# A change to a kernel

A Trainium2 kernel in Tile. Each change is traced through the code before it is run; then its result is given, and at the end why.

## The inputs

From the reference program:

~~~python
D_MODEL = 1024
BATCH = 1
SEQ = 512
DEPTH = 1
CHUNK = 64
Q_BLOCK = 128
MEM_LEN = 256
MIX_WIDTH = D_MODEL
FOX_WIDTH = MIX_WIDTH // 2
FOX_HEAD_DIM = 64
FOX_HEADS = FOX_WIDTH // FOX_HEAD_DIM
GLA_WIDTH = MIX_WIDTH - FOX_WIDTH
GLA_HEADS = 4
GLA_VALUE_DIM = GLA_WIDTH // GLA_HEADS
GLA_KEY_DIM = GLA_VALUE_DIM // 2
GLA_KEY_WIDTH = GLA_HEADS * GLA_KEY_DIM
GLA_GATE_RANK = 16
GLA_TAU = 16.0
XATTN_HEADS = 4
XATTN_HEAD_DIM = D_MODEL // XATTN_HEADS
D_FF = 4 * D_MODEL
EPS = 1e-6
IN_SIZES = (FOX_WIDTH, FOX_WIDTH, FOX_WIDTH, FOX_HEADS,
            GLA_KEY_WIDTH, GLA_KEY_WIDTH, GLA_WIDTH, GLA_GATE_RANK, GLA_WIDTH)
IN_WIDTH = sum(IN_SIZES)
DEPTH_2 = 2
N_A_LAYERS = DEPTH_2 // 2
N_B_LAYERS = DEPTH_2 - N_A_LAYERS
CONV_WIDTH = 31
HEAD_DIM = 64
N_HEADS = D_MODEL // HEAD_DIM
N_KV_HEADS = N_HEADS // 4
GROUP = N_HEADS // N_KV_HEADS
WINDOW = 128
BLOCK = 128
N_BUCKETS = 32
MAX_DISTANCE = 128
D_FF_2 = -(-8 * D_MODEL // (3 * 256)) * 256
NEG_INF = -1e30
def setup_inputs(seed=0):
    out = dict(first_inputs(seed))
    for name, value in second_inputs(seed + 1).items():
        if name != "x":
            out[name + "_2"] = value
    return out
def setup_inputs(seed=0):
    import zlib
    import numpy as np
    out = dict(_drawn_inputs(seed))
    spreads = {}
    factors = {'fox_b_f': 2.769,
     'fox_q_norm_g': 8.0,
     'fox_k_norm_g': 8.0,
     'gla_b_gate': 8.0,
     'gla_out_norm_g': 6.251,
     'norm_xattn_g': 8.0,
     'norm_mem_g': 8.0,
     'xattn_q_norm_g': 8.0,
     'xattn_k_norm_g': 8.0,
     'norm_mlp_g': 3.053,
     'conv_b_pw1_2': 49.09,
     'conv_b_dw_2': 27.128,
     'conv_ln_b_2': 53.76,
     'conv_b_pw2_2': 33.712,
     'norm_kv_2': 28.008,
     'sinks_2': 32.184,
     'norm_ffn_2': 8.0,
     'conv_ln_g_2': 8.0,
     'rel_bias_2': 3.026}
    for name, (base, spread) in spreads.items():
        noise = np.random.default_rng([zlib.crc32(name.encode()), seed]).standard_normal(out[name].shape)
        drawn = base * np.exp(spread * noise) if base else spread * noise
        out[name] = __import__('jax').numpy.asarray(drawn.astype(out[name].dtype))
    for name, factor in factors.items():
        out[name] = (out[name] * factor).astype(out[name].dtype)
    return out
~~~

## The kernel

This version passes the check below. Parts that the changes do not touch are left out, as marked.

~~~python
import math
from contextlib import ExitStack
import numpy as np
import concourse.bass as bass
import concourse.tile as tile
from concourse import bass_utils, mybir
from concourse._compat import with_exitstack
F32 = mybir.dt.float32
F32R = mybir.dt.float32r
BF16 = mybir.dt.bfloat16
I32 = mybir.dt.int32
U8 = mybir.dt.uint8
AF = mybir.ActivationFunctionType
ALU = mybir.AluOpType
AX = mybir.AxisListType
PSUM = bass.MemoryType.PSUM
DRAM = bass.MemoryType.DRAM
P = 128
D = 1024
S = 512
NT = D // P
NB = S // P
M = 256
DFF2 = 2816
NF2 = DFF2 // P
EPS = 1e-6
NEG = -1e30
TAPS = 31
PAD = TAPS - 1
FQ, FK, FV, FF, GQ, GK, GV, GLR, GR = 0, 512, 1024, 1536, 1544, 1800, 2056, 2568, 2584
COLS = {}
_n = 0
for _name, _w in [
    ("g_mix", 8), ("g_xat", 8), ("g_mem", 8), ("g_mlp", 8), ("g_mix0", 8), ("g_mix1", 8),
    ("g_ffn0", 8), ("g_ffn1", 8), ("g_kv", 8), ("g_fin", 8), ("b_pw1", 16), ("b_dw", 8),
    ("ln_g", 8), ("ln_b", 8), ("b_pw2", 8), ("b_gate", 2), ("g_gla", 4), ("g_fq", 1),
    ("g_fk", 1), ("g_xq", 2), ("g_xk", 2), ("b_f", 1), ("sinks", 16), ("w_dw", 8 * TAPS),
    ("rel", 16), ("w_g2", 256),
]:
    COLS[_name] = (_n, _w)
    _n += _w
NCOL = _n
PAIRS = [(t, 4 + t) for t in range(4)] + [(8 + t, 12 + t) for t in range(4)]
HPERM = [h for pair in PAIRS for h in pair]
FBLK = [8, 7, 7]
CUT = [(3, 19)] * 7 + [(10, 24)]
def t5_bucket_onehot():
    max_exact = 16
    d = np.arange(128)
    ratio = np.log(np.maximum(d, 1).astype(np.float32) / np.float32(max_exact)) / np.float32(
        math.log(128 / max_exact))
    large = max_exact + (ratio.astype(np.float32) * np.float32(16)).astype(np.int32)
    b = np.where(d < max_exact, d, np.minimum(large, 31))
    oh = np.zeros((P, 384), np.float32)
    for dd in range(128):
        oh[b[dd], 255 - dd] = 1.0
    neg = np.full((P, 384), NEG, np.float32)
    neg[:, 128:256] = 0.0
    return oh, neg
def shape_constants():
    ident = np.eye(P, dtype=np.float32)
    ones = np.ones((P, P), np.float32)
    q = np.arange(P)
    causal = np.where(q[None, :] <= q[:, None], 0.0, NEG).astype(np.float32)
    glam = ((q[:, None] // 64 == q[None, :] // 64) & (q[:, None] <= q[None, :])).astype(np.float32)
    reset = np.ones((P, S), np.float32)
    reset[:, ::64] = 0.0
    sel = np.zeros((P, 8), np.float32)
    for h in range(8):
# ... lines 70 to 72 left out
        sel[96 + h, h] = 1.0
    oh, neg = t5_bucket_onehot()
    return np.concatenate([ident, ones, causal, glam, reset, sel, oh, neg], axis=1)
KC = {"ident": (0, 128), "ones": (128, 128), "causal": (256, 128), "glam": (384, 128),
      "reset": (512, 512), "sel": (1024, 8), "oh": (1032, 384), "neg": (1416, 384)}
PHASES = ["mix", "xattn", "mlp", "conv", "ffn0", "band", "ffn1"]
def weight_plan(phases):
    r = lambda a, n: list(range(a, a + n))
    fm = lambda w, cols, r0=0, nk=8: ("fm", w, r0, nk, cols)
    tm = lambda w, c0: [("tm", w, 0, 4, r(c0, 512)), ("tm", w, 512, 4, r(c0, 512))]
    plan = []
    for ph in phases:
        if ph == "mix":
            first = r(FF, 8) + [-1] * 24 + r(GLR, 16) + [-1] * 80
            cols = first + r(GK, 256) + r(GQ, 256) + r(GR, 512) + [-1] * 128
            plan += [fm("w_in", cols[i * 256:(i + 1) * 256]) for i in range(5)]
            for c in (GV, FK, FV, FQ):
                plan += tm("w_in", c)
            for c in (0, 512, 1024, 1536) if "xattn" in phases else ():
                plan += tm("xattn_wkv", c)
            plan += [fm("w_out", r(i * 256, 256)) for i in range(4)]
        elif ph == "xattn":
            plan += [fm("xattn_wq", r(i * 256, 256)) for i in range(4)]
            plan += [fm("xattn_wo", r(i * 256, 256)) for i in range(4)]
        elif ph == "mlp":
            for fb in range(4):
                plan += [fm("mlp_w1", r(fb * 1024 + i * 256, 256)) for i in range(4)]
                plan += [fm("mlp_w2", r(i * 256, 256), fb * 1024) for i in range(4)]
        elif ph == "conv":
            plan += [fm("conv_w_pw1_2", r(i * 128, 128) + r(D + i * 128, 128)) for i in range(8)]
            plan += [fm("conv_w_pw2_2", r(i * 256, 256)) for i in range(4)]
        elif ph in ("ffn0", "ffn1"):
            l = int(ph[-1])
# ... lines 106 to 117 left out
def pack_weights(inp, plan):
    out = np.zeros((len(plan), P, 2048), np.float32)
    cache = {}
    def get(w):
        if w not in cache:
            if isinstance(w, tuple):
                cache[w] = np.asarray(inp[w[0]])[w[1]]
            else:
                a = np.asarray(inp[w])
                cache[w] = a[0] if a.ndim == 3 else a
        return cache[w]
    qr = [h * 64 + i for h in HPERM for i in range(64)]
    for u, (kind, w, r0, nk, cols) in enumerate(plan):
# ... lines 131 to 137 left out
def pack_cols(inp):
    c = np.zeros((P, NCOL), np.float32)
    def put(name, a):
        o, w = COLS[name]
        assert a.shape[1] == w, (name, a.shape)
        c[:a.shape[0], o:o + w] = a
    fmv = lambda v: np.asarray(v).reshape(-1, P).T
    A = lambda n: np.asarray(inp[n])
# ... lines 146 to 174 left out
def drive(main, filler):
    due = 0.0
    for want in main:
        due += want
        while due > 0:
            step = next(filler, None)
            if step is None:
                due = 0.0
                break
            due -= step
    return filler
def drain(filler):
    for _ in filler:
        pass
class Builder:
    def __init__(self, ctx, tc, phases, xT, memT, wst, cst, kst, out):
# ... lines 191 to 193 left out
        pool = lambda name, bufs=1, **k: ctx.enter_context(tc.tile_pool(name=name, bufs=bufs, **k))
# ... lines 195 to 202 left out
        self.u_loaded = 0
        self.u_split = 0
        self.u_used = 0
        self.raw, self.spl = {}, {}
        self.n = 0
    def nm(self, s):
        self.n += 1
        return f"{s}_{self.n}"
    def tmp(self, shape=None, dt=F32, name="t"):
        return self.tp.tile(shape or [P, S], dt, tag="t2k", name=self.nm(name))
    def small(self, shape, dt=F32, name="s"):
        return self.sp.tile(shape, dt, tag="small", name=self.nm(name), bufs=24)
    def bank(self, name="ps"):
        return self.pp.tile([P, S], F32, tag="ps", name=self.nm(name))
    def act_quad(self, name, halves=(0, 1)):
        a = {}
        for h in halves:
            for part in "HL":
                t = self.ap_.tile([P, 4, S], F32R, tag="a8", name=self.nm(name + part))
                a["q" + part, h] = t
                for k in range(4):
                    a[part, 4 * h + k] = t[:, k, :]
        return a
    @staticmethod
    def kt(a, part, k):
        return a[part, k]
    def col(self, name, i=0, n=1):
        o, w = COLS[name]
        return self.cst[:, o + i:o + i + n]
    def usize(self, u):
        kind, w, r0, nk, cols = self.plan[u]
        return nk, len(cols)
    def load(self, parts=None, i=0):
        u = self.u_loaded
        if u >= len(self.plan):
            return
        nk, c = self.usize(u)
        n = nk * c
        t = self.wp.tile([P, 2048], F32, tag="raw", name=self.nm("raw"))
        self.nc.sync.dma_start(out=t[:, :n], in_=self.wst[u, :, :n])
        self.raw[u] = t
        self.u_loaded += 1
    def open_unit(self):
        u = self.u_split
        nk, c = self.usize(u)
        H = self.wp.tile([P, 2048], F32R, tag="wH", name=self.nm("wH"))
        L = self.wp.tile([P, 2048], F32R, tag="wL", name=self.nm("wL"))
        view = lambda t: t[:, :nk * c].rearrange("p (k c) -> p k c", c=c)
        self.spl[u] = (view(H), view(L), nk)
        self.u_split += 1
        return H, L
    def split_cols(self, raw, H, L, s):
        self.nc.scalar.copy(H[:, s], raw[:, s])
        self.nc.vector.tensor_tensor(L[:, s], raw[:, s], H[:, s].bitcast(F32), ALU.subtract)
    def split(self):
        u = self.u_split
        if u >= len(self.plan):
            return
        while self.u_loaded <= u:
            self.load()
        nk, c = self.usize(u)
        raw = self.raw.pop(u)
        H, L = self.open_unit()
        self.split_cols(raw, H, L, slice(0, nk * c))
    def unit(self):
        u = self.u_used
        while self.u_split <= u:
            self.split()
        self.u_used += 1
        while self.u_loaded <= u + 2 and self.u_loaded < len(self.plan):
            self.load()
        if self.u_split <= u + 1:
            self.split()
        return self.spl.pop(u)
    def mm3(self, out, aH, aL, bH, bL, start, stop):
        mm = self.nc.tensor.matmul
        mm(out, lhsT=aH, rhs=bH, start=start, stop=False)
        mm(out, lhsT=aH, rhs=bL, start=False, stop=False)
        mm(out, lhsT=aL, rhs=bH, start=False, stop=stop)
    def fm_steps(self, ps, W, ct, x, ks, first, last, n=S):
        H, L, nk = W
        cs = slice(ct * P, (ct + 1) * P)
        for k in ks:
            self.mm3(ps[:, :n], H[:, k, cs], L[:, k, cs], self.kt(x, "H", k)[:, :n],
                     self.kt(x, "L", k)[:, :n], k == first, k == last)
            yield 0.65
    def fm_gen(self, W, ct, x, done):
        nk = W[2]
        ps = self.bank("mm")
        yield from self.fm_steps(ps, W, ct, x, range(nk), 0, nk - 1)
        done(ps)
    def fm(self, W, ct, x):
        out = []
        drain(self.fm_gen(W, ct, x, out.append))
        return out[0]
    def tm_gen(self, x, nb, evac):
        banks = [self.bank("mm") for _ in range(nb)]
        for half in range(2):
            H, L, nk = self.unit()
            for b in range(nb):
                ts = slice(b * P, (b + 1) * P)
                for k in range(4):
                    kk = half * 4 + k
# ... lines 306 to 310 left out
    def kouter(self, x, prepare):
        W = []
        ps = [self.bank("mm") for _ in range(4)]
        for k in range(4):
            prepare(k)
            if not W:
                W = [self.unit(), self.unit()] if self.u_used else self.first_units(2)
            for c in range(4):
                drain(self.fm_steps(ps[c], W[c // 2], c % 2, x, [k], 0, 7))
        for k in range(4, 8):
            prepare(k)
        return ps, lambda c: drain(self.fm_steps(ps[c], W[c // 2], c % 2, x, range(4, 8), 0, 7))
    def newton(self, v, n, out=None):
        nc = self.nc
        y = out if out is not None else self.small([P, n])
        i = self.small([P, n], I32)
        t = self.small([P, n])
        nc.vector.tensor_scalar(i, v.bitcast(I32), 1, None, ALU.arith_shift_right)
        nc.vector.tensor_scalar(y.bitcast(I32), i, -1, 0x5F3759DF, ALU.mult, ALU.add)
        for _ in range(3):
            nc.vector.tensor_tensor(t, y, y, ALU.mult)
            nc.vector.scalar_tensor_tensor(t, t, -0.5, v, ALU.mult, ALU.mult)
            nc.vector.scalar_tensor_tensor(y, t, 1.5, y, ALU.add, ALU.mult)
        return y
    def ssq_add(self, tiles_seen, src, n=S, eng=None):
        nc = self.nc
        if tiles_seen == 0:
            self.ssq = self.sp.tile([P, S], F32, tag="ssq", name=self.nm("ssq"), bufs=2)
            nc.scalar.activation(self.ssq[:, :n], src, AF.Square)
        else:
            q = self.tmp(name="sq")
            nc.scalar.activation(q[:, :n], src, AF.Square)
            (eng or nc.gpsimd).tensor_tensor(self.ssq[:, :n], self.ssq[:, :n], q[:, :n], ALU.add)
    def token_sums(self, src, n=S):
        nb = n // P
        ps = self.bank()
        for j in range(nb):
            self.nc.tensor.matmul(ps[:, j:j + 1], lhsT=src[:, j * P:(j + 1) * P], rhs=self.ones[:, 0:1],
                                  start=True, stop=True)
        return ps[:, :nb]
    def rms_col(self, n=S):
        nc = self.nc
        nb = n // P
        s = self.token_sums(self.ssq, n)
        v = self.small([P, nb])
        nc.vector.tensor_scalar(v, s, 1.0 / D, EPS, ALU.mult, ALU.add)
        r = self.sp.tile([P, nb], F32, tag="rcol", name=self.nm("rcol"), bufs=3)
        self.newton(v, nb, r)
        return r
    def bcast_ps(self, r, nb):
        nc = self.nc
        dg = self.tmp([P, nb, P], name="dg")
        ps = self.bank()
        for j in range(nb):
            nc.vector.tensor_scalar(dg[:, j, :], self.ident, r[:, j:j + 1], None, ALU.mult)
        nc.tensor.matmul(ps[:, :nb * P], lhsT=self.ones, rhs=dg.rearrange("p a b -> p (a b)"), start=True, stop=True)
        return ps
    def bcast(self, r, nb):
        ps = self.bcast_ps(r, nb)
        rb = self.sp.tile([P, S], F32, tag="rbc", name=self.nm("rbc"), bufs=2)
        self.nc.scalar.copy(rb[:, :nb * P], ps[:, :nb * P])
        return rb
    def split_gain(self, x, k, src, gcol, n=S):
        H, L = self.kt(x, "H", k)[:, :n], self.kt(x, "L", k)[:, :n]
        self.nc.scalar.activation(H, src, AF.Copy, scale=gcol)
        self.nc.vector.scalar_tensor_tensor(L, src, gcol, H.bitcast(F32), ALU.mult, ALU.subtract)
    def split_ap(self, H, L, src):
        self.nc.scalar.copy(H, src)
        self.nc.vector.tensor_tensor(L, src, H.bitcast(F32), ALU.subtract)
    def split_plain(self, x, k, src):
        self.split_ap(x["H", k], x["L", k], src)
    def add_h(self, t, ps, bias=None):
        nc = self.nc
        if bias is None:
            nc.vector.tensor_tensor(self.h[:, t, :], ps, self.h[:, t, :], ALU.add)
        else:
            nc.vector.scalar_tensor_tensor(self.h[:, t, :], ps, bias, self.h[:, t, :], ALU.add, ALU.add)
    def finish_h(self, t):
        if t == 0 and self.gnext:
            self.x = self.act_quad("x")
        if self.gnext:
            self.split_gain(self.x, t, self.h[:, t, :], self.col(self.gnext, t))
            self.ssq_add(t, self.h[:, t, :])
        elif self.phases[-1] == "ffn1":
            self.ssq_add(t, self.h[:, t, :], eng=self.nc.vector)
            self.nc.scalar.activation(self.h[:, t, :], self.h[:, t, :], AF.Copy, scale=self.col("g_fin", t))
    def first_units(self, n):
        us = []
        for u in range(n):
            us.append(self.spl.pop(u))
            self.u_used += 1
        return us
    def build(self):
# ... lines 404 to 406 left out
        self.cst = self.cp.tile([P, NCOL], F32, name="cst")
        self.kst = self.cp.tile([P, 512], F32, name="kst")
        self.h = self.hp.tile([P, NT, S], F32, name="h")
        self.ident = self.kst[:, 0:128]
        self.ones = self.kst[:, 128:256]
# ... lines 412 to 416 left out
        for u in range(2):
            raws.append(self.wp.tile([P, 2048], F32, tag="raw", name=self.nm("raw")))
# ... lines 419 to 431 left out
        def prepare(k):
            if k in self.prepared:
                return
            self.prepared.add(k)
            self.finish_h(k)
            if k % 2 == 0:
                for u in range(2):
                    nk, c = self.usize(u)
                    if k < nk:
                        self.split_cols(raws[u], *hl[u], slice(k * c, min(k + 2, nk) * c))
# ... lines 442 to 453 left out
    def final(self):
        nc = self.nc
        if self.phases[-1] == "ffn1":
            r = self.rms_col()
            rb = self.bcast_ps(r, 4)
            for k in range(NT):
                o = self.tmp(name="o")
                nc.vector.tensor_tensor(o, self.h[:, k, :], rb, ALU.mult)
                (nc.sync, nc.scalar)[k % 2].dma_start(out=self.out[:, k, :], in_=o)
        else:
            nc.sync.dma_start(out=self.out, in_=self.h)
    def project(self, y, bias=None, early=None):
        tiles = {}
        units = []
        def finish(t):
            self.add_h(t, tiles[t], None if bias is None else self.col(bias, t))
            self.finish_h(t)
        def pre(ks, n):
            for t in range(n):
                if t % 2 == 0:
                    units.append(self.unit())
                tiles[t] = self.bank("mm")
                yield from self.fm_steps(tiles[t], units[t // 2], t % 2, y, ks, ks[0], None)
        def rest(done_ks):
            ks = [k for k in range(8) if k not in done_ks]
            n = len(tiles)
            for t in range(8):
                if t >= n:
                    if t % 2 == 0:
                        units.append(self.unit())
                    tiles[t] = self.fm(units[t // 2], t % 2, y)
                else:
                    drain(self.fm_steps(tiles[t], units[t // 2], t % 2, y, ks, None, ks[-1]))
                finish(t)
        return pre, rest
    def tm_rows(self, ps, r):
        o = self.tmp(name="row")
        self.nc.scalar.activation(o, ps, AF.Copy, scale=r)
        return o
# ... lines 493 to 508 left out
    def transposes(self, x):
        ps = self.bank().rearrange("p (a b) -> p a b", b=P)
        for t in range(4):
            self.nc.tensor.transpose(ps[:, t, :], x[:, t * P:(t + 1) * P], self.ident)
        return ps
    def logsig(self, ps, bias, n, rows=P):
        nc = self.nc
        a, g = self.tmp(name="lsa")[:rows, :n], self.tmp(name="lsg")[:rows, :n]
        nc.scalar.activation(a, ps, AF.Abs, bias=bias)
        nc.scalar.activation(a, a, AF.Exp, scale=-1.0)
        nc.scalar.activation(a, a, AF.Ln, bias=1.0)
        nc.vector.tensor_scalar(g, ps, bias, 0.0, ALU.add, ALU.min)
        nc.vector.tensor_tensor(g, g, a, ALU.subtract)
        return g
    def ph_mix(self, ph):
        nc, tc = self.nc, self.tc
        p1 = self.scope.enter_context(tc.tile_pool(name="p1", bufs=1))
        gfn, self.gnext = self.gnext, self.gfirst
        E = {}
        sel = p1.tile([P, 8], F32R, name="sel")
# ... lines 529 to 531 left out
        idb, cab = p1.tile([P, P], BF16, name="idb"), p1.tile([P, P], BF16, name="cab")
        nc.vector.tensor_copy(idb, self.ident)
        nc.vector.tensor_copy(cab, self.causal)
        gm = p1.tile([P, P], U8, name="gm")
        nc.vector.tensor_copy(gm, self.glam)
        fv = p1.tile([P, 4, S], F32, name="fv")
        chl = p1.tile([P, S], F32R, name="chl")
        nc.gpsimd.memset(chl.bitcast(F32), 0.0)
        qk, rows = {}, {"fk": [], "fq": []}
        def turn(nm):
            o = self.ap_.tile([P, 4, S], F32, tag="a8", name=self.nm(nm))
            qk[nm] = o
            if nm == "fq":
                gs = self.small([P, 1])
                nc.vector.tensor_scalar(gs, self.col("g_fq"), 0.125, None, ALU.mult)
            else:
                gs = self.col("g_fk")
            for b in range(4):
                ps = self.transposes(rows[nm][b])
                nc.scalar.activation(o[:, :, b * P:(b + 1) * P], ps, AF.Copy, scale=gs)
        with tc.tile_pool(name="pg", bufs=1) as pool:
# ... lines 553 to 557 left out
            def dense():
                yield from put("fk")
                self.head_norm(rows["fk"], 8, 64)
                yield from tm(lambda b, ps: nc.scalar.activation(fv[:, b, :], ps, AF.Copy, scale=r[:, b:b + 1]))
# ... lines 562 to 567 left out
        self.px = self.scope.enter_context(tc.tile_pool(name="px", bufs=1))
        pre, rest = self.project(y)
        def dense2():
            if "xattn" in self.phases:
                yield from self.memory_kv()
            yield from pre(range(4, 8), 3)
# ... lines 574 to 585 left out
        def scores(i):
            h, b = items[i]
            t, j = h // 2, h % 2
            n = (b + 1) * P
            rs, cs = slice(j * 64, j * 64 + 64), slice(j * 64, j * 64 + 40)
            ps = self.bank("fs")
            nc.tensor.matmul(ps[:, :n], lhsT=qk["fq"][rs, t, b * P:n], rhs=qk["fk"][rs, t, :n], start=True, stop=False)
            nc.tensor.matmul(ps[:, :n], lhsT=sel[cs, h:h + 1].to_broadcast([40, P]), rhs=chl[cs, :n],
                             start=False, stop=False)
            nc.tensor.matmul(ps[:, b * P:n], lhsT=idb, rhs=cab, start=False, stop=True)
            probs[i] = self.softmax(ps[:, :n], n)
        def turn(i):
            h, b = items[i]
            n = (b + 1) * P
            ps = self.bank("ft")
            p = probs.pop(i)
            for kb in range(b + 1):
                nc.tensor.transpose(ps[:, kb * P:(kb + 1) * P], p[:, kb * P:(kb + 1) * P], self.ident)
            pt = self.tmp(name="pt")
            (nc.vector.tensor_copy if b == 3 else nc.scalar.copy)(pt[:, :n], ps[:, :n])
            pts[i] = pt
        def values(i):
            h, b = items[i]
            t, j = h // 2, h % 2
            rs = slice(j * 64, j * 64 + 64)
            if t not in po:
                po[t] = self.bank("fo")
            pt = pts.pop(i)
            for kb in range(b + 1):
                nc.tensor.matmul(po[t][rs, b * P:(b + 1) * P], lhsT=fv[:, kb, h * 64:(h + 1) * 64],
                                 rhs=pt[:, kb * P:(kb + 1) * P], start=kb == 0, stop=kb == b)
            if j == 1 and b == 0:
                self.split_plain(y, t, po[t])
# ... lines 619 to 627 left out
    def gla_front(self, pool, chl, E):
        nc = self.nc
        T = lambda shape, name, dt=F32: pool.tile(shape, dt, name=name)
# ... lines 631 to 635 left out
        rb = self.bcast(r, 4)
        more(1)
        W = {}
        def tile_fm(i):
            if i < 4:
                if i >= 2:
                    more(i)
                return ps4[i]
            if i % 2 == 0:
                W[0] = self.unit()
            return self.fm(W[0], i % 2, x)
# ... lines 647 to 649 left out
        def ev_k(t):
            ps = ps4[1 + t]
            gk = self.tmp(name="gk")
            nc.vector.tensor_tensor(gk, ps, rb, ALU.mult)
            gks.append(gk)
# ... lines 655 to 668 left out
        for t in range(2):
# ... lines 670 to 673 left out
            bc.append(pool.tile([P, S], F32, name=f"bc{t}"))
            nc.vector.tensor_tensor_scan(bc[t], reset, g, 0.0, ALU.mult, ALU.add)
        kd, qd = T([P, 2, S], "kd"), T([P, 2, S], "qd")
# ... lines 677 to 708 left out
        gv = self.ap_.tile([P, 4, S], F32, tag="a8", name="gv")
        drain(self.tm_gen(x, 4, lambda b, ps: nc.scalar.activation(gv[:, b, :], ps, AF.Copy, scale=r[:, b:b + 1])))
        E.update(r=r, kd=kd, qd=qd, k2t=k2t, dec=dec, sg=sg, gv=gv)
    def gla_back(self, pool, gm, E):
        nc = self.nc
        kd, qd, k2t, dec, sg, gv = (E[n] for n in ("kd", "qd", "k2t", "dec", "sg", "gv"))
        sprev = self.ap_.tile([P, 2, 8, P], F32, tag="a8", name="sprev")
# ... lines 716 to 718 left out
        def scores(bp, j):
            rs = slice(j * 64, j * 64 + 64)
            att = pool.tile([P, 2, 2, P], F32, tag="att", name=self.nm("att"), bufs=4)
            nc.gpsimd.memset(att, 0.0)
            ps = self.bank().rearrange("p (a t c) -> p a t c", a=2, t=2)
            for a in range(2):
                ts = slice((2 * bp + a) * P, (2 * bp + a + 1) * P)
                for t in range(2):
                    nc.tensor.matmul(ps[:, a, t, :], lhsT=kd[rs, t, ts], rhs=qd[rs, t, ts], start=True, stop=True)
            nc.vector.copy_predicated(att, gm.unsqueeze(1).unsqueeze(1).to_broadcast([P, 2, 2, P]), ps)
            atts[bp, j] = att
# ... lines 730 to 749 left out
        on = []
# ... lines 751 to 781 left out
    def softmax(self, ps, n):
        nc = self.nc
        m, s = self.small([P, 1]), self.small([P, 1])
        nc.vector.reduce_max(m, ps, axis=AX.X, negate=True)
        p = self.tmp(name="p")
        nc.scalar.activation(p[:, :n], ps, AF.Exp, bias=m, accum_out=s)
        nc.vector.reciprocal(s, s)
        nc.vector.tensor_scalar(p[:, :n], p[:, :n], s, None, ALU.mult)
        return p
    def memory_kv(self):
        nc = self.nc
        keep = self.ssq
        raw = []
# ... lines 795 to 799 left out
        for part in "HL":
            t = self.ap_.tile([P, 8, M], F32R, tag="a8", name=self.nm("mx"))
# ... lines 802 to 807 left out
        gqk = self.px.tile([P, 2], F32, name="gqk")
        nc.vector.tensor_tensor(gqk, self.col("g_xq", 0, 2), self.col("g_xk", 0, 2), ALU.mult)
        kx = self.px.tile([P, 8, M], F32, name="kx")
        vx = self.px.tile([P, 2, D], F32, name="vx")
        self.kx, self.vx = kx, vx
        rm = [None]
        def put(rows):
            def ev(b, ps):
                if rm[0] is None:
                    rm[0] = self.rms_col(M)
                rows.append(self.tm_rows(ps, rm[0][:, b:b + 1]))
            return ev
        rows = [[], []]
        def turn(g):
            for b in range(2):
                ps = self.transposes(rows[g][b])
                for j in range(2):
                    nc.scalar.activation(kx[:, 4 * g + j:4 * g + 4:2, b * P:(b + 1) * P], ps[:, j::2, :], AF.Copy,
                                         scale=gqk[:, j:j + 1])
# ... lines 827 to 834 left out
    def ph_xat(self, ph):
# ... lines 836 to 839 left out
        st = {}
        with tc.tile_pool(name="p3", bufs=2) as pool:
            r2 = pool.tile([P, 4], F32, name="r2", bufs=1)
            r16 = pool.tile([P, 4], F32, name="r16", bufs=1)
            qs, rqs = {}, {}
            def queries(hd):
                W = self.unit()
                q = pool.tile([P, 2, S], F32, tag="q", name=self.nm("q"))
# ... lines 848 to 850 left out
                    def done(ps):
                        nc.scalar.copy(q[:, i, :], ps)
                        s = self.tmp(name="xsq")
                        nc.scalar.activation(s, ps, AF.Square)
                        sq.append(s)
# ... lines 856 to 862 left out
            def factors(hd):
                sm = self.token_sums(st[hd])
                v = self.small([P, 4])
                nc.vector.tensor_tensor(v, sm, r2, ALU.mult)
                nc.vector.tensor_scalar(v, v, 1.0 / 256, EPS, ALU.mult, ALU.add)
                rq = pool.tile([P, 4], F32, tag="rq", name=self.nm("rq"))
                self.newton(v, 4, rq)
                nc.vector.tensor_tensor(rq, rq, r16, ALU.mult)
                rqs[hd] = rq
# ... lines 872 to 891 left out
            def turn(hd, bp):
                p = probs.pop((hd, bp))
                ps = self.bank("xt").rearrange("p (k a b) -> p k a b", k=2, a=2)
                for kb in range(2):
                    for j in range(2):
                        nc.tensor.transpose(ps[:, kb, j, :], p[:, j, kb * P:(kb + 1) * P], self.ident)
                pt = self.tmp([P, 2, 2, P], name="xpt")
                (nc.vector.tensor_copy if bp else nc.scalar.copy)(pt, ps)
                pts[hd, bp] = pt.rearrange("p k a b -> p k (a b)")
            def values(hd, bp):
                pt = pts.pop((hd, bp))
                if bp == 0:
                    pos[hd] = [self.bank("xo") for _ in range(2)]
                for dh in range(2):
                    c = hd * 256 + dh * P
                    o = pos[hd][dh][:, bp * 256:(bp + 1) * 256]
                    for kb in range(2):
                        nc.tensor.matmul(o, lhsT=vx[:, kb, c:c + P], rhs=pt[:, kb, :], start=kb == 0, stop=kb == 1)
                    if bp == 1:
                        self.split_plain(y, 2 * hd + dh, pos[hd][dh])
# ... lines 912 to 926 left out
            for hd in range(4):
                f = queries(hd + 1) if hd < 3 else pre(range(6), 3)
                drain(drive(attend(hd), f))
            rest(range(6))
    def ph_mlp(self, ph):
        nc = self.nc
        x = self.x
        rb = None
        for fb in range(4):
            hid = self.act_quad("hid")
            for u in range(4):
                W = self.unit()
                for i in range(2):
                    ps = self.fm(W, i, x)
                    if rb is None:
                        rb = self.rms_late()
                    t = self.tmp(name="u")
                    nc.vector.scalar_tensor_tensor(t, ps, 0.0, rb, ALU.max, ALU.mult)
                    nc.scalar.activation(t, t, AF.Square)
                    self.split_plain(hid, 2 * u + i, t)
            self.down(hid, fb == 3)
    def rms_late(self):
        return self.bcast(self.rms_col(), 4)
    def down(self, hid, last):
        for u in range(4):
            W = self.unit()
            for i in range(2):
                t = 2 * u + i
                self.add_h(t, self.fm(W, i, hid))
                if last:
                    self.finish_h(t)
    def ph_ffn(self, ph):
        nc = self.nc
        x = self.x
        rb = None
        for bi, n in enumerate(FBLK):
            hid = self.act_quad("hid")
            for j in range(n):
                W = self.unit()
                pg = self.fm(W, 0, x)
                if rb is None:
                    rb = self.rms_late()
                g = self.tmp(name="g")
                nc.vector.tensor_tensor(g, pg, rb, ALU.mult)
                nc.scalar.activation(g, g, AF.Silu)
                nc.gpsimd.tensor_tensor(g, g, rb, ALU.mult)
                pu = self.fm(W, 1, x)
                nc.vector.tensor_tensor(g, pu, g, ALU.mult)
                self.split_plain(hid, j, g)
            self.down(hid, bi == 2)
    def ph_con(self, ph):
        nc, tc = self.nc, self.tc
        x = self.x
        st = {}
        with tc.tile_pool(name="pc", bufs=1) as pool:
            neg = pool.tile([P, P], F32, name="neg")
            nc.gpsimd.memset(neg, -1.0 / P)
            ys = [pool.tile([P, S], F32, name=f"cy{t}") for t in range(NT)]
            wd = lambda t, k: self.col("w_dw", t * TAPS + k)
            glus = {}
            psum_of, side = {}, {}
            sums = self.bank("cs")
            def gate(t, pa, pg):
                rb = st["rb"]
                a = self.tmp(name="ca")
                g = self.tmp(name="cg")
                nc.vector.tensor_tensor(g, pg, rb, ALU.mult)
                nc.vector.tensor_tensor(a, pa, rb, ALU.mult)
                nc.scalar.activation(g, g, AF.Sigmoid, bias=self.col("b_pw1", 8 + t))
                glu = pool.tile([P, PAD + S], F32, tag="glu", name=self.nm("glu"), bufs=3)
                nc.gpsimd.memset(glu[:, :PAD], 0.0)
                nc.vector.scalar_tensor_tensor(glu[:, PAD:], a, self.col("b_pw1", t), g, ALU.add, ALU.mult)
                glus[t] = glu
            def taps_pe(t, ks):
                pc = self.bank("pc")
                for i, k in enumerate(ks):
                    dg = pool.tile([P, P], F32, tag="dgw", name=self.nm("dgw"), bufs=6)
                    nc.scalar.activation(dg, self.ident, AF.Copy, scale=wd(t, k))
                    nc.tensor.matmul(pc, lhsT=dg, rhs=glus[t][:, k:k + S], start=i == 0, stop=t < 2 and i == len(ks) - 1)
                psum_of[t] = pc
            def centre(t):
                nc.tensor.matmul(psum_of[t], lhsT=neg, rhs=st["y0"], start=False, stop=True)
            def taps_side(t, kd):
                glu = glus[t]
                y2 = pool.tile([P, S], F32, tag="cyb", name=self.nm("cyb"), bufs=2)
                nc.scalar.activation(y2, glu[:, kd:kd + S], AF.Identity, scale=wd(t, kd), bias=self.col("b_dw", t))
                for k in range(kd + 1, TAPS):
                    pr = pool.tile([P, S], F32, tag="cpr", name=self.nm("cpr"), bufs=3)
                    nc.scalar.activation(pr, glu[:, k:k + S], AF.Copy, scale=wd(t, k))
                    nc.gpsimd.tensor_tensor(y2, y2, pr, ALU.add)
                side[t] = y2
            def taps(t, kp, kd):
                y, glu = ys[t], glus[t]
                y3 = pool.tile([P, S], F32, tag="cyc", name=self.nm("cyc"), bufs=2)
                acc = {0: psum_of[t], 1: None}
                dst = {0: y, 1: y3}
                for n, k in enumerate(range(kp, kd)):
                    c = (n + 1) % 2
                    g = glu[:, k:k + S]
                    if acc[c] is None:
                        nc.vector.tensor_scalar(dst[c], g, wd(t, k), None, ALU.mult)
                    else:
                        nc.vector.scalar_tensor_tensor(dst[c], g, wd(t, k), acc[c], ALU.mult, ALU.add)
                    acc[c] = dst[c]
                nc.gpsimd.tensor_tensor(side[t], side[t], y3, ALU.add)
                nc.vector.tensor_tensor(y, y, side[t], ALU.add)
                if t == 0:
                    st["y0"] = pool.tile([P, S], F32, name="y0")
                    nc.gpsimd.tensor_copy(st["y0"], y)
            def centre_late():
                pm = self.bank("pm")
                nc.tensor.matmul(pm, lhsT=neg, rhs=st["y0"], start=True, stop=True)
                for t in range(2):
                    nc.vector.tensor_tensor(ys[t], ys[t], pm, ALU.add)
            def stats(t):
                q = self.tmp(name="cq")
                nc.scalar.activation(q, ys[t], AF.Square)
                for i, src in enumerate((ys[t], q)):
                    for j in range(4):
                        nc.tensor.matmul(sums[:, 4 * i + j:4 * i + j + 1], lhsT=src[:, j * P:(j + 1) * P],
                                         rhs=self.ones[:, 0:1], start=t == 0 and i == 0 and j == 0,
                                         stop=t == NT - 1 and i == 1 and j == 3)
            cut = lambda t: CUT[t]
            for t in range(NT + 3):
                if t < NT:
                    W = self.unit()
                    pa = self.fm(W, 0, x)
                    if t == 0:
                        st["rb"] = self.rms_late()
                if 0 < t <= NT:
                    taps_pe(t - 1, range(cut(t - 1)[0]))
                    if t > 2:
                        centre(t - 1)
                if t < NT:
                    pg = self.fm(W, 1, x)
                    gate(t, pa, pg)
                    taps_side(t, cut(t)[1])
                if 0 < t <= NT:
                    taps(t - 1, *cut(t - 1))
                if t == 3:
                    centre_late()
                if t > 2:
                    stats(t - 3)
            mv = self.small([P, 8])
            nc.vector.tensor_scalar(mv, sums[:, :8], 1.0 / D, None, ALU.mult)
            v = self.small([P, 4])
            nc.vector.tensor_tensor(v, mv[:, :4], mv[:, :4], ALU.mult)
            nc.vector.tensor_tensor(v, mv[:, 4:], v, ALU.subtract)
            nc.vector.tensor_scalar(v, v, EPS, None, ALU.add)
            rl = self.newton(v, 4)
            nm = self.small([P, 4])
            nc.vector.scalar_tensor_tensor(nm, mv[:, :4], -1.0, rl, ALU.mult, ALU.mult)
            R = self.bcast(rl, 4)
            Q = self.bcast(nm, 4)
            yy = self.act_quad("yc")
            def prepare(t):
                nc.vector.tensor_tensor(ys[t], ys[t], R, ALU.mult)
                (nc.gpsimd if t % 3 == 2 else nc.vector).tensor_tensor(ys[t], ys[t], Q, ALU.add)
                nc.scalar.activation(ys[t], ys[t], AF.Silu, bias=self.col("ln_b", t), scale=self.col("ln_g", t))
                self.split_plain(yy, t, ys[t])
            ps4, more = self.kouter(yy, prepare)
            for t in range(NT):
# ... lines 1089 to 1091 left out
                else:
                    if t % 2 == 0:
                        W = self.unit()
                    ps = self.fm(W, t % 2, yy)
                self.add_h(t, ps, self.col("b_pw2", t))
                self.finish_h(t)
    def rel_table(self):
        nc = self.nc
        oh, ng = self.tmp([P, 384], name="oh"), self.tmp([P, 384], name="ng")
        nc.scalar.dma_start(out=oh, in_=self.kst_d[:, KC["oh"][0]:KC["oh"][0] + 384])
        nc.scalar.dma_start(out=ng, in_=self.kst_d[:, KC["neg"][0]:KC["neg"][0] + 384])
        ps = self.bank()
        o = COLS["rel"][0]
        nc.tensor.matmul(ps[:16, :384], lhsT=self.cst[:32, o:o + 16], rhs=oh[:32, :], start=True, stop=True)
        t = self.tmp([P, 384], name="rt")
        nc.vector.tensor_tensor(t[:16, :], ps[:16, :384], ng[:16, :], ALU.add)
        rel = self.dp.tile([16, P, 384], F32, name="rel")
        nc.scalar.dma_start(out=rel, in_=t[:16, :].unsqueeze(1).to_broadcast([16, P, 384]))
        return bass.AP(rel.tensor, rel.offset + 127, [[383, P], [384 * P, 16], [1, M]])
    def ph_ban(self, ph):
        nc, tc = self.nc, self.tc
        xkv = self.x
        with tc.tile_pool(name="p8", bufs=1) as pool:
            bias = pool.tile([P, 16, M], F32, name="bias")
            kk = pool.tile([P, 2, S], F32, name="kk")
            vv = pool.tile([P, 4, M], F32, name="vv")
            xq = self.act_quad("xq")
            W = self.unit()
            ps = [self.fm(W, i, xkv) for i in range(2)]
            for k in range(NT):
                self.split_gain(xq, k, self.h[:, k, :], self.col("g_mix1", k))
            r = self.rms_col()
            nc.scalar.dma_start(out=bias, in_=self.rel_table())
            H, L, _ = self.unit()
            for b in range(4):
                pv = self.bank("mm")
                ts = slice(b * P, (b + 1) * P)
                for k in range(8):
# ... lines 1130 to 1135 left out
            r8 = pool.tile([P, 4], F32, name="r8")
            nc.vector.tensor_scalar(r8, r, 0.125, None, ALU.mult)
            qs = {}
            def queries(u):
                W = self.unit()
                q = pool.tile([P, 2, S], F32, tag="q", name=self.nm("q"), bufs=2)
                qs[u] = q
                for i in range(2):
                    yield from self.fm_gen(W, i, xq, lambda ps: nc.scalar.copy(q[:, i, :], ps))
# ... lines 1145 to 1148 left out
            def items():
                for u in range(4):
                    for b in range(4):
                        for j in range(2):
                            yield u, b, j
# ... lines 1154 to 1180 left out
            rest(range(4))
    def band_scores(self, st, item, qs, kk, bias, r8):
        nc = self.nc
        u, b, j = item
# ... lines 1185 to 1211 left out
        st["probs"][item] = s
    def band_turn(self, st, item):
        nc = self.nc
        u, b, j = item
        s = st["probs"].pop(item)
        kbs = [1] if b == 0 else [0, 1]
        ps = self.bank("bt").rearrange("p (k a b) -> p k a b", k=2, a=2)
        for kb in kbs:
            for i in range(2):
                nc.tensor.transpose(ps[:, kb, i, :], s[:, i, kb * P:(kb + 1) * P], self.ident)
        pt = self.tmp([P, 2, 2, P], name="bpt")
        (nc.vector.tensor_copy if j else nc.scalar.copy)(pt[:, kbs[0]:], ps[:, kbs[0]:])
        st["pts"][item] = pt.rearrange("p k a b -> p k (a b)")
    def band_values(self, st, item, vv, y):
        nc = self.nc
        u, b, j = item
# ... lines 1228 to 1243 left out
def tile_kernel(ctx, tc, phases, xT, memT, wst, cst, kst, out):
    b = Builder(ctx, tc, phases, xT, memT, wst, cst, kst, out)
    b.scope = ctx.enter_context(ExitStack())
    with tc.manual_schedule(engines={mybir.EngineType.PE}):
        b.build()
def pack(inputs, phases):
    f = np.float32
    fmx = lambda a, n: np.ascontiguousarray(np.asarray(a)[0].T.reshape(NT, P, n).transpose(1, 0, 2))
    return {
        "in_x_dram": fmx(inputs["x"], S),
        "in_mem_dram": fmx(inputs["mem"], M),
        "in_w_dram": pack_weights(inputs, weight_plan(phases)),
        "in_cst_dram": pack_cols(inputs),
        "in_kst_dram": shape_constants(),
    }
def program(arrays, phases):
    import concourse.bacc as bacc
    nc = bacc.Bacc("TRN2", target_bir_lowering=False, num_devices=1)
    args = [nc.dram_tensor(n, a.shape, mybir.dt.from_np(a.dtype), kind="ExternalInput").ap()
            for n, a in arrays.items()]
    args.append(nc.dram_tensor("out_0_dram", (P, NT, S), F32, kind="ExternalOutput").ap())
    with tile.TileContext(nc) as tc:
        tile_kernel(tc, phases, *args)
    return nc
def kernel(**inputs):
    arrays = pack(inputs, PHASES)
    nc = program(arrays, PHASES)
    r = bass_utils.run_bass_kernel_spmd(nc, [arrays], core_ids=[0])
    y = np.asarray(r.results[0]["out_0_dram"])
    return np.ascontiguousarray(y.transpose(2, 1, 0).reshape(1, S, D))
~~~

## The check

Each version is built for the chip and then run in the instruction-level simulator with its race detector on. The run must end, and the outputs must be finite and agree with the reference within bounds. A version can fail by a data race, a semaphore race, a deadlock, NaN or inf, wrong values, a read of memory that it has not written, or a refusal by the build. The simulator fills memory that was never written with NaN and refuses most reads of bytes that still belong to an earlier tile. Tile gives a tile its slot at its first write; tiles of one tag take their slots in the order in which the code first writes them, while other ready work may be reordered; a deadlock over slots is found when the kernel is built.

## Change 1, to the kernel above

~~~diff
--- before.py
+++ after.py
@@ -43,7 +43,7 @@
 PAIRS = [(t, 4 + t) for t in range(4)] + [(8 + t, 12 + t) for t in range(4)]
 HPERM = [h for pair in PAIRS for h in pair]
 FBLK = [8, 7, 7]
-CUT = [(3, 19)] * 7 + [(10, 24)]
+CUT = [(3, 19)] * 7 + [(7, 22)]
 def t5_bucket_onehot():
     max_exact = 16
     d = np.arange(128)
@@ -255,6 +255,10 @@
         self.nc.scalar.copy(H[:, s], raw[:, s])
         self.nc.vector.tensor_tensor(L[:, s], raw[:, s], H[:, s].bitcast(F32), ALU.subtract)
     def split(self):
+        self.split_high()
+        self.split_low()
+    def split_high(self):
+        self.low = None
         u = self.u_split
         if u >= len(self.plan):
             return
@@ -263,15 +267,20 @@
         nk, c = self.usize(u)
         raw = self.raw.pop(u)
         H, L = self.open_unit()
-        self.split_cols(raw, H, L, slice(0, nk * c))
-    def unit(self):
+        n = nk * c
+        self.nc.scalar.copy(H[:, :n], raw[:, :n])
+        self.low = lambda: self.nc.vector.tensor_tensor(L[:, :n], raw[:, :n], H[:, :n].bitcast(F32), ALU.subtract)
+    def split_low(self):
+        if self.low:
+            self.low()
+    def unit(self, ahead=True):
         u = self.u_used
         while self.u_split <= u:
             self.split()
         self.u_used += 1
         while self.u_loaded <= u + 2 and self.u_loaded < len(self.plan):
             self.load()
-        if self.u_split <= u + 1:
+        if ahead and self.u_split <= u + 1:
             self.split()
         return self.spl.pop(u)
     def mm3(self, out, aH, aL, bH, bL, start, stop):
@@ -982,14 +991,13 @@
             neg = pool.tile([P, P], F32, name="neg")
             nc.gpsimd.memset(neg, -1.0 / P)
             ys = [pool.tile([P, S], F32, name=f"cy{t}") for t in range(NT)]
+            y0 = pool.tile([P, S], F32, name="y0")
             wd = lambda t, k: self.col("w_dw", t * TAPS + k)
-            glus = {}
-            psum_of, side = {}, {}
+            glus, psum_of, side, diag = {}, {}, {}, {}
             sums = self.bank("cs")
             def gate(t, pa, pg):
                 rb = st["rb"]
-                a = self.tmp(name="ca")
-                g = self.tmp(name="cg")
+                a, g = self.tmp(name="ca"), self.tmp(name="cg")
                 nc.vector.tensor_tensor(g, pg, rb, ALU.mult)
                 nc.vector.tensor_tensor(a, pa, rb, ALU.mult)
                 nc.scalar.activation(g, g, AF.Sigmoid, bias=self.col("b_pw1", 8 + t))
@@ -997,30 +1005,34 @@
                 nc.gpsimd.memset(glu[:, :PAD], 0.0)
                 nc.vector.scalar_tensor_tensor(glu[:, PAD:], a, self.col("b_pw1", t), g, ALU.add, ALU.mult)
                 glus[t] = glu
+            def diagonals(t, ks):
+                for k in ks:
+                    dg = pool.tile([P, P], F32, tag="dgw", name=self.nm("dgw"), bufs=10)
+                    nc.scalar.activation(dg, self.ident, AF.Copy, scale=wd(t, k))
+                    diag[t, k] = dg
             def taps_pe(t, ks):
-                pc = self.bank("pc")
-                for i, k in enumerate(ks):
-                    dg = pool.tile([P, P], F32, tag="dgw", name=self.nm("dgw"), bufs=6)
-                    nc.scalar.activation(dg, self.ident, AF.Copy, scale=wd(t, k))
-                    nc.tensor.matmul(pc, lhsT=dg, rhs=glus[t][:, k:k + S], start=i == 0, stop=t < 2 and i == len(ks) - 1)
-                psum_of[t] = pc
-            def centre(t):
-                nc.tensor.matmul(psum_of[t], lhsT=neg, rhs=st["y0"], start=False, stop=True)
-            def taps_side(t, kd):
+                pc = psum_of[t] = self.bank("pc")
+                for k in ks:
+                    nc.tensor.matmul(pc, lhsT=diag.pop((t, k)), rhs=glus[t][:, k:k + S], start=k == 0,
+                                     stop=t < 2 and k == ks[-1])
+                if t > 1:
+                    nc.tensor.matmul(pc, lhsT=neg, rhs=y0, start=False, stop=True)
+            def taps_side(t, ks):
                 glu = glus[t]
-                y2 = pool.tile([P, S], F32, tag="cyb", name=self.nm("cyb"), bufs=2)
-                nc.scalar.activation(y2, glu[:, kd:kd + S], AF.Identity, scale=wd(t, kd), bias=self.col("b_dw", t))
-                for k in range(kd + 1, TAPS):
-                    pr = pool.tile([P, S], F32, tag="cpr", name=self.nm("cpr"), bufs=3)
+                y2 = side[t] = pool.tile([P, S], F32, tag="cyb", name=self.nm("cyb"), bufs=2)
+                nc.scalar.activation(y2, glu[:, ks[0]:ks[0] + S], AF.Identity, scale=wd(t, ks[0]),
+                                     bias=self.col("b_dw", t))
+                for k in ks[1:]:
+                    pr = pool.tile([P, S], F32, tag="cpr", name=self.nm("cpr"), bufs=4)
                     nc.scalar.activation(pr, glu[:, k:k + S], AF.Copy, scale=wd(t, k))
                     nc.gpsimd.tensor_tensor(y2, y2, pr, ALU.add)
-                side[t] = y2
-            def taps(t, kp, kd):
+            def taps_main(t, ks, between):
                 y, glu = ys[t], glus[t]
-                y3 = pool.tile([P, S], F32, tag="cyc", name=self.nm("cyc"), bufs=2)
-                acc = {0: psum_of[t], 1: None}
-                dst = {0: y, 1: y3}
-                for n, k in enumerate(range(kp, kd)):
+                y3 = self.tmp(name="cyc")
+                acc, dst = {0: psum_of[t], 1: None}, {0: y, 1: y3}
+                for n, k in enumerate(ks):
+                    if n == len(ks) // 2:
+                        between()
                     c = (n + 1) % 2
                     g = glu[:, k:k + S]
                     if acc[c] is None:
@@ -1028,14 +1040,13 @@
                     else:
                         nc.vector.scalar_tensor_tensor(dst[c], g, wd(t, k), acc[c], ALU.mult, ALU.add)
                     acc[c] = dst[c]
-                nc.gpsimd.tensor_tensor(side[t], side[t], y3, ALU.add)
+                nc.vector.tensor_tensor(y, y, y3, ALU.add)
                 nc.vector.tensor_tensor(y, y, side[t], ALU.add)
                 if t == 0:
-                    st["y0"] = pool.tile([P, S], F32, name="y0")
-                    nc.gpsimd.tensor_copy(st["y0"], y)
-            def centre_late():
+                    nc.scalar.copy(y0, y)
+            def centre_first():
                 pm = self.bank("pm")
-                nc.tensor.matmul(pm, lhsT=neg, rhs=st["y0"], start=True, stop=True)
+                nc.tensor.matmul(pm, lhsT=neg, rhs=y0, start=True, stop=True)
                 for t in range(2):
                     nc.vector.tensor_tensor(ys[t], ys[t], pm, ALU.add)
             def stats(t):
@@ -1044,29 +1055,37 @@
                 for i, src in enumerate((ys[t], q)):
                     for j in range(4):
                         nc.tensor.matmul(sums[:, 4 * i + j:4 * i + j + 1], lhsT=src[:, j * P:(j + 1) * P],
-                                         rhs=self.ones[:, 0:1], start=t == 0 and i == 0 and j == 0,
+                                         rhs=self.ones[:, 0:1], start=t == 2 and i == 0 and j == 0,
                                          stop=t == NT - 1 and i == 1 and j == 3)
-            cut = lambda t: CUT[t]
-            for t in range(NT + 3):
-                if t < NT:
-                    W = self.unit()
-                    pa = self.fm(W, 0, x)
-                    if t == 0:
-                        st["rb"] = self.rms_late()
-                if 0 < t <= NT:
-                    taps_pe(t - 1, range(cut(t - 1)[0]))
-                    if t > 2:
-                        centre(t - 1)
-                if t < NT:
-                    pg = self.fm(W, 1, x)
-                    gate(t, pa, pg)
-                    taps_side(t, cut(t)[1])
-                if 0 < t <= NT:
-                    taps(t - 1, *cut(t - 1))
-                if t == 3:
-                    centre_late()
-                if t > 2:
-                    stats(t - 3)
+            with tc.manual_schedule():
+                diagonals(0, range(CUT[0][0]))
+                for t in range(NT + 1):
+                    if t < NT:
+                        W = self.unit(ahead=False)
+                        pa = self.fm(W, 0, x)
+                        if t == 0:
+                            st["rb"] = self.rms_late()
+                    if t:
+                        taps_pe(t - 1, range(CUT[t - 1][0]))
+                    if t < NT:
+                        pg = self.fm(W, 1, x)
+                        gate(t, pa, pg)
+                        if t + 1 < NT:
+                            diagonals(t + 1, range(CUT[t + 1][0]))
+                        self.split_high()
+                    if t == 5:
+                        centre_first()
+                    late = {4: [2], 5: [3], 6: [0, 4], 7: [1, 5], 8: [6, 7]}.get(t, [])
+                    for i in late:
+                        if i < 7:
+                            stats(i)
+                    if t < NT:
+                        taps_side(t, range(CUT[t][1], TAPS))
+                    if t:
+                        taps_main(t - 1, range(*CUT[t - 1]), self.split_low if t < NT else lambda: None)
+                    else:
+                        self.split_low()
+                stats(7)
             mv = self.small([P, 8])
             nc.vector.tensor_scalar(mv, sums[:, :8], 1.0 / D, None, ALU.mult)
             v = self.small([P, 4])
~~~

### Trace

1. The diff, hunk by hunk.
- `CUT`: the last entry goes from (10, 24) to (7, 22).
- `split` is cut into `split_high` (ScalarE copy into `wH`, stores closure `self.low`) and `split_low` (VectorE subtract into `wL`). `unit` gains `ahead`.
- `y0` is allocated at the top. `ca` and `cg` move to one line.
- New `diagonals`; tag `dgw` goes from 6 to 10 bufs. `taps_pe` takes in the centring matmul. `cpr` goes from 3 to 4 bufs. `y3` moves from tag `cyc` to `t2k`, and `taps_main` gains `between`.
- `y3` is added on VectorE, `y0` is copied on ScalarE, and `centre_late` is renamed.
- `stats`: `start` moves from t == 0 to t == 2.
- The loop now has 9 trips inside `tc.manual_schedule()` with no engine list, and a new stats order.

2. Tap coverage. Tiles 0 to 6: PE taps 0..2, VectorE 3..18, side 19..30. Tile 7: 0..6, 7..21, 22..30. All 31 taps appear once. In `taps_main`, n=0 gives c=1 and `tensor_scalar` into y3; n=1 gives c=0, which reads `psum_of[t]` as the only PSUM input and writes y. The sum is y + y3 + side, as before.

3. Unit bookkeeping. Let u0 be the first conv unit. The previous phase's `unit()` split u0 ahead.
- t=0: `unit(ahead=False)` pops u0. `split_high` opens u0+1, and the `else: self.split_low()` finishes it.
- t=1: u_split = u0+2 > u, so there is no extra split. `split_high` opens u0+2, and `between` fires at n=8.
- t=7: `split_high` opens u0+8, the first pw2 unit; `between` writes its L during tile 6.
- t=8: `between` is the empty lambda, so no low is repeated.
- `kouter` then pops u0+8 with both halves written.

Nothing between `split_high` and `split_low` calls `unit`, so `self.low` is never replaced while pending. Each L is written at least one trip before `mm3` reads it.

4. Can delayed `wL` or `raw` slots close a cycle? The `wp` bufs are in the left-out `__init__`. `kouter` holds two units, and `unit()` splits one more ahead of their readers in code. That third split only waits for a release, so at least 2 slots are needed. At trip t, H(u+1) needs the slot of u-1, whose matmuls ended in trip t-1. `load` at trip t fetches u+2 while raw(u+1) waits for its split. raw(u) was released by the low of trip t-1, which precedes the load in code. Every release precedes its allocation.

5. `dgw` slots. `diagonals(t+1)` is issued in trip t, while diag(t) is read in `taps_pe(t)` of trip t+1.
- t=0: diag0 (3) and diag1 (3) are live, 6 in all.
- t=1: `taps_pe(0)` frees 3, then diag2 is written, 6 again.
- t=6: `taps_pe(5)` frees diag5; diag6 (3) plus diag7 (7) makes 10.

`bufs=10` fits exactly. The diag7 writes need only the releases from `taps_pe(5)` and earlier, which precede them in code. With the old cut of 10 the count would have been 13, which explains the `CUT` change.

6. `y0`. It is written by `nc.scalar.copy(y0, y)` at the end of `taps_main(0)`, in trip 1. The first read is `if t > 1` in `taps_pe(2)`, in trip 3. `centre_first` in trip 5 reads y0 and modifies ys[0] and ys[1] after the copy. Group flags on `pc`: `start=k == 0`; the stop is on the last tap for tiles 0 and 1, otherwise on the `neg` matmul. Each tile receives the centring term once.

7. Stats order against readiness. ys[i] is complete in trip i+1.
- Trip 4: stats(2), ready since trip 3.
- Trip 5: stats(3), ready since trip 4.
- Trip 6: stats(0), centred in trip 5, and stats(4), ready since trip 5.
- Trip 7: stats(1) and stats(5), the latter ready since trip 6.
- Trip 8: stats(6); 7 is skipped by `if i < 7`.
- `stats(7)` follows `taps_main(7)`.

All eight tiles are counted once, each after its final write.

8. Flags on `sums`. Does the first issued matmul carry `start`? It is stats(2), i=0, j=0, and the condition is `t == 2 and i == 0 and j == 0`. The Trainium skill, "PSUM — Partial Sum Buffer", states that this flag clears the written-bits of the whole bank on the quadrants written, and that later matmuls overwrite where the bit is clear and add where it is set. Columns 1..7 are therefore overwritten by tile 2, and the other tiles accumulate. The same page warns that a second start in the bank would wipe the sums; none exists, as `cs` is live throughout and owns its bank. It also states that matmuls start and complete in program order. The stop falls on the last matmul of stats(7).

9. PSUM slots, tag `ps`; the bufs line is left out. Peak in trip 5: cs, pa(5), pc(4), pg(5), pm, which is 5 banks. pc(t-1) is released at n=1 of `taps_main` in the same trip, and pa and pg in `gate`. In trip 0, `rms_late` adds two short-lived banks beside cs and pa. No tile but cs survives a trip, and each reader is issued before the next trip's allocations.

10. Other tags.
- `glu` (3): glu(t) is written while glu(t-1) is live, so 2.
- `cyb` (2): side(t) is written in trip t, and side(t-1) is released at the end of that trip. side(t) takes the slot of side(t-2), released in trip t-1.
- `cpr` (4): each tile is consumed by the GpSimd add on the next line.
- `t2k`: g, a, up to two q, and y3 per trip, plus `dg` from `rms_late` in trip 0, each fully consumed before the trip ends.

With all engines held to code order and every release earlier in code than the allocation needing it, sequential execution is a valid schedule, so no cycle forms. How the nested `manual_schedule()` treats its boundary is not printed.

11. Space in pool `pc`, per partition: `dgw` +4×512 = +2048 B, `cpr` +2048 B, `cyc` −2×2048 = −4096 B, `y0` unchanged. The net change is 0.

12. Ordering and legality of the new instructions.
- `nc.scalar.copy(y0, y)` is fp32 SBUF to SBUF. Its read of ys[0] precedes the VectorE write in `centre_first`, a dependence Tile tracks on the tile.
- The adds `y, y, y3` and `y, y, side[t]` have both inputs from partition 0, and their same-engine dependence gets a generated semaphore.
- In the loop GpSimd touches only `glu`, `y2` and `pr`, all in SBUF.
- Removing the GpSimd add of y3 drops the wait of GpSimd on VectorE. The wait of VectorE on side[t] remains through the final add.
- ScalarE reading ys[i] for `Square` touches no PSUM bank.

13. Weighing. No fault follows from the printed lines. The riskiest new access is the moved start on `sums`, closed by `4: [2]` being the first stats call. Next is the exact fill of `dgw` in trip 6, closed by `bufs=10` against 3+7. The residual risk lies in unseen pool depths under the full manual schedule. The version should pass.

Verdict before the run: it passes the check (chance of passing: 82 in 100).

### Result

The version passed the check.

## Why change 1 passed

A near version deadlocked:

~~~text
DeadlockException: Deadlock detected!
Tile raw_1068_6620 (needed by I-6621, InstDMACopy from kernel.py::242) is waiting for a slot of tag 'raw' of pool 'w' (bufs=2); all of that tag's slots are held by raw_1007_6314, raw_1034_6457.
Tile dgw_1048_6536 (needed by I-6537, InstActivation from kernel.py::1011) is waiting for a slot of tag 'dgw' of pool 'pc' (bufs=10); all of that tag's slots are held by dgw_1014_6379, dgw_1015_6381, dgw_1016_6383, dgw_1041_6522, dgw_1042_6524, dgw_1043_6526, dgw_1044_6528, dgw_1045_6530, dgw_1046_6532, dgw_1047_6534.
If the tiles on a line above must be live at the same time, raise bufs= for their tag or give some of them another tag.
[cut]
~~~

From that version to this one:

~~~diff
--- before.py
+++ after.py
@@ -44,5 +44,5 @@
 HPERM = [h for pair in PAIRS for h in pair]
 FBLK = [8, 7, 7]
-CUT = [(3, 19)] * 7 + [(10, 24)]
+CUT = [(3, 19)] * 7 + [(7, 22)]
 def t5_bucket_onehot():
     max_exact = 16
~~~

The tightest place is tag `dgw`. `diagonals(t + 1, ...)` is issued in trip t, two trips before `taps_pe(t + 1)` reads those tiles, so two tiles' diagonals are live together. In trip 6 that is diag 6 (3 tiles) and diag 7. With `(7, 22)` the sum is 3 + 7 = 10, exactly `bufs=10`.

The near version has `(10, 24)`: 3 + 10 = 13. Its message lists ten holders, three (dgw_1014 to dgw_1016) and seven (dgw_1041 to dgw_1047), with dgw_1048, the eighth diagonal of tile 7, waiting. The three are freed only by `taps_pe(6)` in trip 7, which follows `pa = self.fm(W, 0, x)` on TensorE. That needs the `wH` copy from `self.split_high()`, issued on ScalarE after the stuck diagonal. The cycle closes because the manual schedule holds ScalarE to code order; the message fits that order. The `raw` line is likely a consequence: its holders wait for their splits.

The rule, live tiles of a tag within `bufs`, comes from the message; the counts come from the code. The build finds this deadlock, so no program results. The original kernel had `(10, 24)` with 6 bufs, protected because each `dg` was followed at once by its matmul.

The trace in hindsight. Step 5 decided it: 3 + 7 = 10 against `bufs=10`, and the 13 it gave for the old cut is the near version's deadlock. Step 9 overcounts the PSUM banks, without harm to the verdict. `cs` takes its slot at its first write, `stats(2)` in trip 4, so it holds no bank in trip 0. In trip 5 `gate` releases pa and pg before `centre_first` writes pm, so in code order the peak is 4 banks, not 5. Step 4 rested on the left-out `__init__`; the message settles `raw` at 2 slots, which suffices: at trip t's load only raw(u+1) is held. Step 9 rested on the unprinted `ps` depth, and step 10 on the unprinted `t2k` depth and on the guess that `manual_schedule()` holds all engines to code order. The clean build settles that these depths suffice, and the message fits the guess. Behaviour on the chip: not run.

To carry over. When producers are moved a trip or more ahead of their readers under a manual schedule, add up the live tiles of that tag at the trip where two batches overlap, using the largest batch (here the last `CUT` entry), and compare with `bufs`.
